# Pooling and latent attention layer, retention layer, final RMS normalisation

A Trainium2 kernel in Tile, and a series of changes to it. Each change is traced through the code, then its result is given.

The kernel keeps 512 tokens of width 1024 on chip, transposed, and runs two layers over them. Each large matmul operand is split into a float32r high part and a low remainder, and `mm3` sums three products in a PSUM tile. The first layer runs a pooling branch and a loop of eight attention heads; the second runs four retention heads whose value and gate products share sums of halves. Tiles come from tags with fixed slot counts in one SBUF pool and one PSUM pool: a tile takes a slot at its first write and gives it back after its last read. Data dependencies, slot order within a tag and a few pinned instructions order the engines.

## The inputs

The reference program's inputs, by name, type and shape:

~~~text
x: float32 [1, 512, 1024]
positions: int32 [1, 512]
a_norm_g: float32 [1, 1024]
a_w_in: float32 [1, 1024, 3648]
a_q_norm_g: float32 [1, 384]
a_w_uq: float32 [1, 384, 1536]
a_kv_norm_g: float32 [1, 128]
a_w_ukv: float32 [1, 128, 2048]
a_pool_w: float32 [1, 4, 256, 256]
a_pool_scale: float32 [1, 1024]
a_w_out: float32 [1, 2048, 1024]
r_norm_g: float32 [1, 1024]
r_w_in: float32 [1, 1024, 6144]
r_decay_fwd: float32 [1, 4]
r_decay_bwd: float32 [1, 4]
r_gn_g: float32 [1, 2048]
r_w_out: float32 [1, 2048, 1024]
final_norm_g: float32 [1024]
~~~

## The kernel

This version passes the check below.

~~~python
import math
from contextlib import ExitStack
import numpy as np
import concourse.bass as bass
import concourse.tile as tile
from concourse import mybir
from concourse._compat import with_exitstack
from concourse.masks import make_identity
F32 = mybir.dt.float32
F32R = mybir.dt.float32r
I32 = mybir.dt.int32
I16 = mybir.dt.int16
AF = mybir.ActivationFunctionType
ALU = mybir.AluOpType
AX = mybir.AxisListType
P = 128
T = 512
DM = 1024
EPS = 1e-6
TWO_PI = 2.0 * math.pi
INV_2PI = 1.0 / TWO_PI
PIECES = (6.28125, 0.0019378662109375, -2.562999725341797e-06, 3.968374073792802e-09)
RND = 12582912.0
PI_LO = 3.1415925
WINDOWS = (2, 4, 8, 16)
PAD = 16
AN, QN, KVN, PSC, RN, GN = 0, 8, 11, 12, 20, 28
NVEC = 44
@with_exitstack
def trunk(ctx: ExitStack, tc: tile.TileContext, x, positions, a_norm_g, a_w_in, a_q_norm_g, a_w_uq,
          a_kv_norm_g, a_w_ukv, a_pool_w, a_pool_scale, a_w_out, r_norm_g, r_w_in, r_decay_fwd,
          r_decay_bwd, r_gn_g, r_w_out, final_norm_g, freqs, edges, x_turned, vectors, out):
    nc = tc.nc
    sb = ctx.enter_context(tc.tile_pool(name="sb", bufs=1))
    ps = ctx.enter_context(tc.tile_pool(name="ps", bufs=1, space=bass.MemoryType.PSUM))
    count = [0]
    BUFS = {"hT": 16, "xT": 8, "y": 8, "V": 8, "qk": 8, "pt": 8, "t": 9, "l1": 13,
            "raw": 4, "wH": 4, "wL": 3, "tw": 2, "x2": 2, "sm": 24}
    PBUFS = {"mm": 4, "sc": 2, "tr": 2}
    def S(tag, shape=(P, T), dt=F32):
        count[0] += 1
        return sb.tile(list(shape), dt, tag=tag, name=f"{tag}_{count[0]}", bufs=BUFS[tag])
    def C(name, shape, dt=F32):
        return sb.tile(list(shape), dt, tag=name, name=name, bufs=1)
    def PS(tag):
        count[0] += 1
        return ps.tile([P, T], F32, tag=tag, name=f"{tag}_{count[0]}", bufs=PBUFS[tag])
    mm = nc.tensor.matmul
    act = nc.scalar.activation
    V = nc.vector
    G = nc.gpsimd
    pin = tc.keep_in_program_order
    def f(ap):
        return ap.bitcast(F32)
    def mm3(pt, lH, lL, rH, rL, st, sp, pin=False):
        i = mm(pt, lhsT=lH, rhs=rH, start=st, stop=False)
        if pin:
            tc.keep_in_program_order(i)
        mm(pt, lhsT=lH, rhs=rL, start=False, stop=False)
        mm(pt, lhsT=lL, rhs=rH, start=False, stop=sp)
    cuts = [None, None]
    def split(src, tag):
        h = S(tag, dt=F32R)
        l = S(tag, dt=F32R)
        cuts[:] = nc.scalar.copy(h, src), V.tensor_sub(l, src, f(h))
        return h, l
    def wunit(src, *dims):
        return wsplit(*wload(src, *dims))
    def wload(src, *dims):
        n = int(np.prod(dims))
        names = "abc"[:len(dims)]
        pat = f"p ({' '.join(names)}) -> p {' '.join(names)}"
        kw = dict(zip(names, dims))
        raw = S("raw", (P, 1024))
        rv = raw[:, :n].rearrange(pat, **kw) if len(dims) > 1 else raw[:, :n]
        if isinstance(src, list):
            for i, one in enumerate(src):
                nc.sync.dma_start(rv[:, :, i], one)
        else:
            nc.sync.dma_start(rv, src)
        return raw, n, pat, kw, len(dims)
    def wsplit(raw, n, pat, kw, nd, cuts=1, then=lambda i: i):
        h = S("wH", (P, 1024), F32R)
        l = S("wL", (P, 1024), F32R)
        for i in range(cuts):
            c = slice(i * n // cuts, (i + 1) * n // cuts)
            then(nc.scalar.copy(h[:, c], raw[:, c]))
            then(V.tensor_sub(l[:, c], raw[:, c], f(h[:, c])))
        if nd > 1:
            return h[:, :n].rearrange(pat, **kw), l[:, :n].rearrange(pat, **kw)
        return h[:, :n], l[:, :n]
    mhalf = C("mhalf", (P, 8))[:, 0:4]
    cols = C("cols", (P, 48))[:, 0:NVEC]
    fq = C("fq", (P, 8))[:, 0:4]
    edge = C("edge", (P, 64))
    dec = C("dec", (P, 8))
    ssq = C("ssq", (P, 16))
    lg = C("lg", (P, 8))
    nlb = C("nlb", (P, 8))
    fsum = C("fsum", (P, 16))
    r2, nr2, r2s = [C(n, (P, 8))[:, 0:4] for n in ("r2", "nr2", "r2s")]
    C("fill", (P, 16))
    w_in = a_w_in[0]
    G.memset(mhalf, -0.5)
    nc.scalar.dma_start(cols, vectors)
    pin(nc.scalar.copy(fsum[:, 0:4], mhalf))
    xT = [S("xT") for _ in range(8)]
    xt = []
    def w_cols(w, c0):
        return wunit(w[:, c0:c0 + P].rearrange("(k p) n -> p k n", p=P), 8, P)
    raws = []
    def load_pair(q):
        raw = S("raw", (P, 1024))
        for i in range(2):
            k = 2 * q + i
            nc.sync.dma_start(xT[k], x_turned[k])
            nc.sync.dma_start(raw[:, i * 384:(i + 1) * 384], w_in[k * P:(k + 1) * P, 0:384])
        raws.append(raw)
    for q in range(3):
        load_pair(q)
    zero = S("t", dt=F32R)
    G.memset(f(zero), 0.0)
    warm = PS("sc")
    for i in range(8):
        mm(warm, lhsT=zero[:, 0:P], rhs=zero, start=True, stop=True)
    ident = C("ident", (P, P))
    make_identity(nc, ident)
    ones = C("ones", (P, P), F32R)
    G.memset(f(ones), 1.0)
    def col(i):
        return cols[:, i:i + 1]
    def pow_mhalf(sums, scale):
        v = S("sm", (P, 4))
        V.tensor_scalar(out=v, in0=sums, scalar1=scale, scalar2=EPS, op0=ALU.mult, op1=ALU.add)
        r = S("sm", (P, 4))
        G.tensor_tensor(out=r, in0=v, in1=mhalf, op=ALU.pow)
        return r
    def token_sums(sq):
        h, l = split(sq, "t")
        pt = PS("tr")
        tc.keep_in_program_order(mm(pt, lhsT=ones, rhs=h, start=True, stop=False))
        mm(pt, lhsT=ones, rhs=l, start=False, stop=True)
        sums = S("sm", (P, 4))
        junk = S("t")
        for t in range(4):
            tk = slice(t * P, (t + 1) * P)
            V.scalar_tensor_tensor(out=junk[:, tk], in0=pt[:, tk], scalar=1.0, in1=ident, op0=ALU.mult,
                                   op1=ALU.mult, accum_out=sums[:, t:t + 1])
        return sums
    def bcast(r, scale=1.0):
        if scale != 1.0:
            rs = S("sm", (P, 4))
            V.tensor_scalar(out=rs, in0=r, scalar1=scale, scalar2=1.0, op0=ALU.mult, op1=ALU.mult)
            r = rs
        rh = S("sm", (P, 4), F32R)
        V.tensor_copy(rh, r)
        rl = S("sm", (P, 4))
        V.tensor_sub(rl, r, f(rh))
        dh = S("t", dt=F32R)
        dl = S("t", dt=F32R)
        for t in range(4):
            tk = slice(t * P, (t + 1) * P)
            V.tensor_scalar(out=dh[:, tk], in0=ident, scalar1=f(rh)[:, t:t + 1], scalar2=1.0,
                            op0=ALU.mult, op1=ALU.mult)
            act(dl[:, tk], ident, AF.Copy, scale=rl[:, t:t + 1])
        pt = PS("tr")
        tc.keep_in_program_order(mm(pt, lhsT=ones, rhs=dh, start=True, stop=False))
        mm(pt, lhsT=ones, rhs=dl, start=False, stop=True)
        return pt
    later = []
    def tick(n):
        for _ in range(min(n, len(later))):
            later.pop(0)()
    def tables(ci, sgn, tag, work):
        r, k, kh, c, s = S(work), S(work), S(work), S(tag), S(tag)
        def ts(out, a, s1, s2, o0, o1):
            later.append(lambda: V.tensor_scalar(out=out, in0=a, scalar1=s1, scalar2=s2, op0=o0, op1=o1))
        def stt(out, a, sc, b, o1=ALU.add):
            later.append(lambda: V.scalar_tensor_tensor(out=out, in0=a, scalar=sc, in1=b, op0=ALU.mult, op1=o1))
        later.append(lambda: pin(V.tensor_scalar(out=r, in0=posf, scalar1=fq[:, ci:ci + 1], scalar2=1.0,
                                                 op0=ALU.mult, op1=ALU.mult)))
        ts(k, r, INV_2PI, RND, ALU.mult, ALU.add)
        ts(k, k, RND, 1.0, ALU.subtract, ALU.mult)
        ts(kh, k, 1.0 / 4096.0, RND, ALU.mult, ALU.add)
        ts(kh, kh, RND, 4096.0, ALU.subtract, ALU.mult)
        stt(k, kh, -1.0, k)
        for part in (kh, k):
            for pc in PIECES[:3]:
                stt(r, part, -pc, r)
        stt(k, kh, 1.0, k)
        stt(r, k, -PIECES[3], r)
        ts(k, r, INV_2PI, RND, ALU.mult, ALU.add)
        ts(k, k, RND, 1.0, ALU.subtract, ALU.mult)
        for pc in PIECES:
            stt(r, k, -pc, r)
        ts(r, r, PI_LO, -PI_LO, ALU.min, ALU.max)
        later.append(lambda: act(s, r, AF.Sin, scale=sgn))
        stt(k, r, -1.0, r, ALU.min)
        later.append(lambda: act(c, k, AF.Sin, bias=fq[:, 3:4]))
        return c, s
    hH, hL = [], []
    held = [PS("mm") for _ in range(3)]
    def x_pair(q):
        wh = S("wH", (P, 1024), F32R)
        wl = S("wL", (P, 1024), F32R)
        for i in range(2):
            k = 2 * q + i
            h = S("hT", dt=F32R)
            l = S("hT", dt=F32R)
            pin(act(h, xT[k], AF.Copy, scale=col(AN + k)))
            c = slice(i * 384, (i + 1) * 384)
            pin(nc.scalar.copy(wh[:, c], raws[q][:, c]))
            pin(V.scalar_tensor_tensor(out=l, in0=xT[k], scalar=col(AN + k), in1=f(h), op0=ALU.mult,
                                       op1=ALU.subtract))
            pin(V.tensor_sub(wl[:, c], raws[q][:, c], f(wh[:, c])))
            hH.append(h)
            hL.append(l)
        return [w[:, :768].rearrange("p (k n) -> p k n", k=2) for w in (wh, wl)]
    us = [x_pair(0)]
    load_pair(3)
    nc.sync.dma_start(fq, freqs)
    posf = S("x2")
    posi = S("V", dt=I32)
    nc.sync.dma_start(posi, positions[0].partition_broadcast(P))
    kv_raw = wload(w_in[:, 384:512].rearrange("(k p) n -> p k n", p=P), 8, P)
    for i in range(8):
        v = S("l1")
        nc.sync.dma_start(v, x[0, i // 2 * P:(i // 2 + 1) * P, i % 2 * T:(i % 2 + 1) * T])
        xt.append(v)
    for q in range(4):
        if q < 3:
            us.append(x_pair(q + 1))
        uH, uL = us[q]
        for k in (2 * q, 2 * q + 1):
            for m in range(3):
                ms = slice(m * P, (m + 1) * P)
                mm3(held[m], uH[:, k % 2, ms], uL[:, k % 2, ms], hH[k], hL[k], k == 0, k == 7)
    pin(V.tensor_copy(posf, posi))
    nc.sync.dma_start(edge, edges.partition_broadcast(P))
    nc.sync.dma_start(dec[:, 0:4], r_decay_fwd[0].partition_broadcast(P))
    nc.sync.dma_start(dec[:, 4:8], r_decay_bwd[0].partition_broadcast(P))
    def gemm_T(w, c0, nm, evac, hH, hL, first=None):
        for m in range(nm):
            uH, uL = wsplit(*first) if first else w_cols(w, c0 + m * P)
            pt = PS("mm")
            for k in range(8):
                mm3(pt, uH[:, k], uL[:, k], hH[k], hL[k], k == 0, k == 7)
            evac(m, pt)
            tick(2)
    cq = []
    def keep_R(m, pt):
        c = S("y")
        V.tensor_mul(c, pt, R)
        cq.append(c)
    for i in range(8):
        act(S("t"), xt[i], AF.Square, accum_out=ssq[:, i:i + 1])
    ss = S("sm", (P, 4))
    V.tensor_reduce(out=ss, in_=ssq[:, 0:8].rearrange("p (t q) -> p t q", q=2), axis=AX.X, op=ALU.add)
    R = C("R", (P, T))
    rp = bcast(pow_mhalf(ss, 1.0 / DM))
    nc.scalar.copy(R, rp)
    for m in range(3):
        keep_R(m, held[m])
    gemm_T(w_in, 384, 1, keep_R, hH, hL, kv_raw)
    raw = S("raw", (P, 1024))
    r3 = raw[:, 0:512].rearrange("p (k n) -> p k n", k=8)
    nc.sync.dma_start(r3, w_in[:, 512:576].rearrange("(k p) n -> p k n", p=P))
    u = S("wH", (P, 1024), F32R)
    u3 = u.rearrange("p (k n) -> p k n", k=8)
    nc.scalar.copy(u3[:, :, 0:64], r3)
    V.tensor_sub(u3[:, :, 64:128], r3, f(u3[:, :, 0:64]))
    krp = PS("sc")
    for k in range(8):
        mm(krp, lhsT=u3[:, k], rhs=hH[k], start=k == 0, stop=False)
        mm(krp, lhsT=u3[:, k], rhs=hL[k], start=False, stop=k == 7)
    def rope_rows(pt, c, s):
        raw = S("t")
        sw = S("t")
        t1 = S("t")
        nc.scalar.copy(raw, pt)
        for b in range(4):
            o = b ^ 1
            nc.sync.dma_start(sw[b * 32:(b + 1) * 32], raw[o * 32:(o + 1) * 32])
        V.tensor_mul(t1, raw, c)
        V.tensor_mul(sw, sw, s)
        V.tensor_add(t1, t1, sw)
        return t1
    kr = S("y")
    low = S("t")
    nc.scalar.copy(low[0:64], krp[64:128])
    V.tensor_add(low[0:64], krp[0:64], low[0:64])
    V.tensor_mul(kr[0:64], low[0:64], R[0:64])
    nc.scalar.copy(kr[64:128], kr[0:64])
    def norm_T(cs, n, gcol, scale):
        sq = S("t")
        act(sq, cs[0], AF.Square)
        for c in cs[1:]:
            s2 = S("t")
            act(s2, c, AF.Square)
            V.tensor_add(sq, sq, s2)
        yield
        r = pow_mhalf(token_sums(sq), 1.0 / n)
        yield
        rb = bcast(r, scale)
        H, L = [], []
        for i, c in enumerate(cs):
            t = S("t")
            V.scalar_tensor_tensor(out=t, in0=c, scalar=col(gcol + i), in1=rb, op0=ALU.mult, op1=ALU.mult)
            h, l = split(t, "l1")
            H.append(h)
            L.append(l)
        yield H, L
    GATE = 1600
    gp = C("gp", (P, 2, T))
    def gate_in(mt):
        def ev(m, pt):
            V.tensor_mul(gp[:, mt % 2], pt, R)
        gemm_T(w_in, GATE + mt * P, 1, ev, hH, hL)
    def gate_pair():
        act(gp, gp, AF.Silu)
    POOL = 576
    W = T + 2 * PAD
    WB = 576
    plu = {}
    def pool_in(gi):
        w = WINDOWS[gi]
        left = w // 2
        right = w - 1 - left
        dd = []
        def pool_ev(m, pt):
            u = S("pt", (P, WB))[:, :W]
            G.memset(u[:, 0:PAD], 0.0)
            G.memset(u[:, PAD + T:], 0.0)
            V.tensor_mul(u[:, PAD:PAD + T], pt, R)
            cur, n, step = u, W, 1
            while step < w:
                nx = S("pt", (P, WB))[:, :W]
                n -= step
                V.tensor_add(nx[:, 0:n], cur[:, 0:n], cur[:, step:step + n])
                cur = nx
                step *= 2
            at = PAD - left
            V.tensor_mul(cur[:, at:at + left], cur[:, at:at + left], edge[:, gi * 16:gi * 16 + left])
            if right:
                V.tensor_mul(cur[:, at + T - right:at + T], cur[:, at + T - right:at + T],
                             edge[:, gi * 16 + 8:gi * 16 + 8 + right])
            d = S("t")
            V.scalar_tensor_tensor(out=d, in0=cur[:, at:at + T], scalar=1.0 / w, in1=u[:, PAD:PAD + T],
                                   op0=ALU.mult, op1=ALU.subtract)
            dd.append(split(d, "qk"))
        gemm_T(w_in, POOL + gi * 256, 2, pool_ev, hH, hL)
        if gi % 2 == 0:
            plu[0] = wunit(a_pool_w[0, gi:gi + 2].rearrange("g (k p) n -> p (g k) n", p=P), 4, 256)
        return dd
    def pool_out(gi, dd, ytag, gated=False):
        plus = plu[0]
        res = []
        if not gated:
            gate_in(8 + gi * 2)
            gate_in(9 + gi * 2)
        gate_pair()
        for m in range(2):
            pt = PS("mm")
            for k in range(2):
                ms = slice(m * P, (m + 1) * P)
                mm3(pt, plus[0][:, (gi % 2) * 2 + k, ms], plus[1][:, (gi % 2) * 2 + k, ms],
                    dd[k][0], dd[k][1], k == 0, k == 1)
            y = S("t")
            V.scalar_tensor_tensor(out=y, in0=pt, scalar=col(PSC + gi * 2 + m), in1=gp[:, m],
                                   op0=ALU.mult, op1=ALU.mult)
            res.append(split(y, ytag))
        return res
    norms = [norm_T(cq[0:3], 384, QN, 192.0 ** -0.5), norm_T(cq[3:4], 128, KVN, 1.0)]
    for n in norms:
        next(n)
    dd = pool_in(0)
    for n in norms:
        next(n)
    gate_in(8)
    (qnH, qnL), (kvH, kvL) = [next(n) for n in norms]
    kvH, kvL = kvH[0], kvL[0]
    gate_in(9)
    ys = pool_out(0, dd, "y", True)
    uq = a_w_uq[0].rearrange("(k p) (h c) -> p k h c", p=P, c=192)
    ukv = a_w_ukv[0].rearrange("p (h c) -> p h c", c=256)
    wout = a_w_out[0]
    def w_out_quarter(kq, ys, evac):
        for mp in range(4):
            uH, uL = wunit(wout[kq * 512:(kq + 1) * 512, mp * 256:(mp + 1) * 256]
                           .rearrange("(k p) n -> p k n", p=P), 4, 256)
            for m2 in range(2):
                pt = PS("mm")
                for k in range(4):
                    mm3(pt, uH[:, k, m2 * P:(m2 + 1) * P], uL[:, k, m2 * P:(m2 + 1) * P],
                        ys[k][0], ys[k][1], k == 0, k == 3)
                evac(mp * 2 + m2, pt)
                tick(3)
    def add_xT(m, pt):
        V.tensor_add(xT[m], pt, xT[m])
    def values(g4):
        uH, uL = wunit(ukv[:, g4 * 4:(g4 + 1) * 4, 128:256], 4, P)
        uH = uH.rearrange("p a b -> p (a b)")
        uL = uL.rearrange("p a b -> p (a b)")
        vH, vL = [], []
        for t in range(4):
            pt = PS("mm")
            tk = slice(t * P, (t + 1) * P)
            mm3(pt, kvH[:, tk], kvL[:, tk], uH, uL, True, True)
            h, l = split(pt, "V")
            vH.append(h)
            vL.append(l)
        return vH, vL
    def q_rope(pair):
        uH, uL = wunit([uq[:, :, 2 * pair + i, 128:192] for i in range(2)], 3, 2, 64)
        pt = PS("mm")
        for k in range(3):
            mm3(pt, uH[:, k].rearrange("p a b -> p (a b)"), uL[:, k].rearrange("p a b -> p (a b)"),
                qnH[k], qnL[k], k == 0, k == 2)
        q = rope_rows(pt, CA, SA)
        s0 = S("l1", dt=F32R)
        s1 = S("l1", dt=F32R)
        nc.scalar.copy(s0[0:64], q[0:64])
        V.tensor_sub(s0[64:128], q[0:64], f(s0[0:64]))
        nc.scalar.copy(s1[64:128], q[64:128])
        V.tensor_sub(s1[0:64], q[64:128], f(s1[64:128]))
        return s0, s1
    knu = {}
    def qk_nope(h):
        uH, uL = wunit(uq[:, :, h, 0:128], 3, P)
        pt = PS("mm")
        for k in range(3):
            mm3(pt, uH[:, k], uL[:, k], qnH[k], qnL[k], k == 0, k == 2)
        q = split(pt, "qk")
        if h % 2 == 0:
            knu[0] = wunit(ukv[:, h:h + 2, 0:128], 2, P)
        uH, uL = knu[0]
        pt = PS("mm")
        mm3(pt, uH[:, h % 2], uL[:, h % 2], kvH, kvL, True, True)
        return q, split(pt, "qk")
    def scores(q, k, st):
        es = []
        for t in range(4):
            tk = slice(t * P, (t + 1) * P)
            pt = PS("sc")
            mm3(pt, q[0][:, tk], q[1][:, tk], k[0], k[1], True, False)
            mm(pt, lhsT=st[:, tk], rhs=KH, start=False, stop=False)
            mm(pt, lhsT=st[:, tk], rhs=KL, start=False, stop=True)
            mx = S("sm", (P, 4))
            V.tensor_reduce(out=mx[:, 0:1], in_=pt, axis=AX.X, op=ALU.max, negate=True)
            e = S("t")
            act(e, pt, AF.Exp, bias=mx[:, 0:1], accum_out=mx[:, 1:2])
            V.reciprocal(mx[:, 2:3], mx[:, 1:2])
            if t % 2:
                act(e, e, AF.Copy, scale=mx[:, 2:3])
            else:
                V.tensor_scalar_mul(e, e, mx[:, 2:3])
            es.append(e)
        return es
    def probs_T(es):
        pH, pL = [], []
        for j in range(4):
            pt = PS("tr")
            for t in range(4):
                nc.tensor.transpose(pt[:, t * P:(t + 1) * P], es[t][:, j * P:(j + 1) * P], ident)
            h, l = split(pt, "pt")
            pH.append(h)
            pL.append(l)
        return pH, pL
    def head_out(pp, vv, hc, g):
        pH, pL = pp
        pt = PS("mm")
        cs = slice(hc * P, (hc + 1) * P)
        for j in range(4):
            mm3(pt, vv[0][j][:, cs], vv[1][j][:, cs], pH[j], pL[j], j == 0, j == 3)
        y = S("t")
        V.tensor_mul(y, pt, g)
        return split(y, "y")
    CA, SA = tables(0, fq[:, 2:3], "l1", "V")
    ys += pool_out(1, pool_in(1), "y")
    w_out_quarter(2, ys, add_xT)
    tick(99)
    kq = rope_rows(kr, CA, SA)
    KH, KL = split(kq, "l1")
    vv = values(0)
    st = q_rope(0)
    qk = qk_nope(0)
    ys = []
    prev = None
    gate_in(0)
    for h in range(8):
        es = scores(qk[0], qk[1], st[h % 2])
        if prev is not None:
            ys.append(head_out(*prev))
        if h == 4:
            vv = values(1)
        if h < 7:
            qk = qk_nope(h + 1)
        if h < 7:
            gate_in(h + 1)
        if h % 2 == 0:
            gate_pair()
        if h == 4:
            w_out_quarter(0, ys, add_xT)
            ys = []
        if h % 2 == 0 and h < 6:
            nst = q_rope(h // 2 + 1)
        if h % 2 == 1:
            st = nst
        prev = (probs_T(es), vv, h % 4, gp[:, h % 2])
    dd2 = pool_in(2)
    ys.append(head_out(*prev))
    ys2 = pool_out(2, dd2, "V") + pool_out(3, pool_in(3), "V")
    cosr, sinr = tables(1, 1.0, "l1", "qk")
    w_out_quarter(1, ys, add_xT)
    tick(99)
    na = S("sm", (P, 8))
    V.scalar_tensor_tensor(out=na, in0=dec, scalar=-1.0, in1=dec, op0=ALU.mult, op1=ALU.min)
    ex = S("sm", (P, 8))
    act(ex, na, AF.Exp)
    den = S("sm", (P, 8))
    V.tensor_scalar(out=den, in0=ex, scalar1=2.0, scalar2=1.0, op0=ALU.add, op1=ALU.mult)
    V.reciprocal(den, den)
    z = S("sm", (P, 8))
    V.tensor_mul(z, ex, den)
    z2 = S("sm", (P, 8))
    V.tensor_mul(z2, z, z)
    acc8 = S("sm", (P, 8))
    V.tensor_scalar(out=acc8, in0=z2, scalar1=1.0 / 19, scalar2=1.0 / 17, op0=ALU.mult, op1=ALU.add)
    for n in range(15, 0, -2):
        V.tensor_mul(acc8, acc8, z2)
        V.tensor_scalar(out=acc8, in0=acc8, scalar1=1.0 / n, scalar2=1.0, op0=ALU.add, op1=ALU.mult)
    V.tensor_mul(acc8, acc8, z)
    V.tensor_scalar(out=lg, in0=dec, scalar1=0.0, scalar2=1.0, op0=ALU.min, op1=ALU.mult)
    V.scalar_tensor_tensor(out=lg, in0=acc8, scalar=-2.0, in1=lg, op0=ALU.mult, op1=ALU.add)
    V.tensor_scalar(out=nlb, in0=lg, scalar1=-1.0, scalar2=1.0, op0=ALU.mult, op1=ALU.mult)
    E = T + 3 * P
    idx = S("l1", (P, 1024), I16)[:, :E]
    idi = S("raw", (P, 1024), I32)[:, :E]
    G.iota(idi, pattern=[[1, E]], base=-3 * P, channel_multiplier=-1)
    G.tensor_copy(idx, idi)
    H2 = T // 2
    forms = [dict() for _ in range(4)]
    hH, hL = [None] * 8, [None] * 8
    wv = r_w_in[0].rearrange("(i two p) n -> p two i n", two=2, p=P)
    def vg_src(h, r, c, i):
        c0 = 4096 - c * 2048 + h * T
        return wv[:, r, 2 * i:2 * i + 2, c0:c0 + T]
    def load(tag, first, *more, then=lambda i: i):
        raw = S(tag, (P, 1024))
        v = raw.rearrange("p (a b) -> p a b", a=2)
        nc.sync.dma_start(v, first)
        for one in more:
            then(G.dma_start(v, one, accum_op=ALU.add))
        return raw
    def first_sums(h, then=lambda i: i):
        return [load("tw", vg_src(h, 0, 0, i), vg_src(h, 0, 1, i), then=then) for i in range(2)]
    tt0 = first_sums(0, pin)
    def close_layer(m, pt):
        V.tensor_add(xT[m], pt, xT[m])
        h = S("hT", dt=F32R)
        l = S("hT", dt=F32R)
        act(h, xT[m], AF.Copy, scale=col(RN + m))
        V.scalar_tensor_tensor(out=l, in0=xT[m], scalar=col(RN + m), in1=f(h), op0=ALU.mult, op1=ALU.subtract)
        hH[m], hL[m] = h, l
        for i, name in enumerate((("A11", "A21"), ("A12", "A22"))[m % 2]):
            forms[m // 2][name] = (h[:, i * H2:(i + 1) * H2], l[:, i * H2:(i + 1) * H2])
    w_out_quarter(3, ys2, close_layer)
    def sums_of_halves(i):
        e, o = S("t"), S("t")
        for z, m in ((e, 2 * i), (o, 2 * i + 1)):
            act(z, xT[m], AF.Copy, scale=col(RN + m))
        z3, z4 = S("t"), S("t")
        one, two = slice(0, H2), slice(H2, T)
        V.tensor_sub(z3[:, one], o[:, two], e[:, two])
        V.tensor_sub(z4[:, one], e[:, one], e[:, two])
        V.scalar_tensor_tensor(out=z3[:, two], in0=z3[:, one], scalar=-1.0, in1=e[:, one],
                               op0=ALU.mult, op1=ALU.subtract)
        V.scalar_tensor_tensor(out=z4[:, two], in0=o[:, one], scalar=-1.0, in1=z3[:, two],
                               op0=ALU.mult, op1=ALU.subtract)
        spare = ["l1"] * 6 + ["x2"] * 2
        for z, names in ((z3, ("S1", "S2")), (z4, ("S3", "S4"))):
            hl = []
            for j in range(2):
                tag = "pt" if z is z3 else spare[2 * i + j]
                hl.append(S(tag, dt=F32R))
            h, l = hl
            nc.scalar.copy(h, z)
            V.tensor_sub(l, z, f(h))
            for j, name in enumerate(names):
                forms[i][name] = (h[:, j * H2:(j + 1) * H2], l[:, j * H2:(j + 1) * H2])
    def decay(h):
        e = gp.rearrange("p a b -> p (a b)")[:, :E]
        V.tensor_scalar(out=e, in0=idx, scalar1=nlb[:, 4 + h:5 + h], scalar2=1.0, op0=ALU.mult, op1=ALU.mult)
        V.scalar_tensor_tensor(out=e, in0=idx, scalar=lg[:, h:h + 1], in1=e, op0=ALU.mult, op1=ALU.min)
        act(e, e, AF.Exp)
        return [e[:, (3 - j) * P:(3 - j) * P + T] for j in range(4)]
    wr = r_w_in[0]
    wo = r_w_out[0]
    acc = [[None] * 2 for _ in range(4)]
    ss2 = S("sm", (P, 8))
    def residual(hf):
        pts = [PS(tag) for tag in ("tr", "tr", "sc", "sc")]
        for t in range(4):
            for k in range(4):
                nc.tensor.transpose(pts[t][:, k * P:(k + 1) * P], xT[hf * 4 + k][:, t * P:(t + 1) * P], ident)
        yield
        for t in range(4):
            acc[t][hf] = S("xT")
            nc.scalar.copy(acc[t][hf], pts[t])
        yield
        for t in range(4):
            act(S("t"), acc[t][hf], AF.Square, accum_out=ss2[:, hf * 4 + t:hf * 4 + t + 1])
        yield
    def qk_gemm(c0, n=2, then=None):
        pts = []
        def ev(m, pt):
            pts.append(pt)
            if then and m == 0:
                then()
        gemm_T(wr, c0, n, ev, hH, hL)
        return pts
    def rope_pair(pts, tag):
        a, b, c, d = S("t"), S("t"), S("t"), S("t")
        V.tensor_mul(a, pts[0], cosr)
        V.tensor_mul(c, pts[0], sinr)
        V.tensor_mul(b, pts[1], sinr)
        V.tensor_mul(d, pts[1], cosr)
        V.tensor_sub(a, a, b)
        V.tensor_add(c, c, d)
        return split(a, tag), split(c, tag)
    def vg(h, tt=None, behind=((), ()), mid=None):
        tags = dict(X=("mm", "mm"), Z=("mm", "tr"), Y=("mm", "sc"))
        ps_ = {n: [PS(t) for t in tt] for n, tt in tags.items()}
        def product(name, a, ws, first):
            for i in range(2):
                wh, wl = S("wH", (P, 1024), F32R), S("wL", (P, 1024), F32R)
                nc.scalar.copy(wh, ws[i])
                V.tensor_sub(wl, ws[i], f(wh))
                last = i == 1
                for p in range(2):
                    o = ps_[a][p]
                    for k2 in range(2):
                        c = slice(k2 * T, (k2 + 1) * T)
                        lh, ll = (x[:, p * P:(p + 1) * P] for x in forms[2 * i + k2][name])
                        mm(o, lhsT=lh, rhs=wh[:, c], start=first and i == 0 and k2 == 0, stop=False,
                           skip_group_check=True)
                        mm(o, lhsT=lh, rhs=wl[:, c], start=False, stop=False, skip_group_check=True)
                        mm(o, lhsT=ll, rhs=wh[:, c], start=False, stop=last and k2 == 1, skip_group_check=True)
        vv = [None] * 4
        gs = [None] * 4
        def value(t, src):
            sm = S("sm", (P, 4))
            act(src, src, AF.Copy, scale=nr2[:, t:t + 1], accum_out=sm[:, 0:1])
            V.tensor_scalar(out=sm[:, 1:2], in0=sm[:, 0:1], scalar1=-1.0 / T, scalar2=1.0, op0=ALU.mult, op1=ALU.mult)
            hh = S("V", dt=F32R)
            ll = S("V", dt=F32R)
            act(hh, src, AF.Identity, bias=sm[:, 1:2])
            V.scalar_tensor_tensor(out=ll, in0=src, scalar=sm[:, 1:2], in1=f(hh), op0=ALU.add, op1=ALU.subtract)
            vv[t] = (hh, ll)
        rng = range(2)
        def src(r, c, i):
            return vg_src(h, r, c, i)
        b11 = [load("raw", src(0, 0, i)) for i in rng]
        if tt is None:
            tt = first_sums(h)
        with ExitStack() as queue:
            for i in behind[0]:
                queue.enter_context(tc.issue_after(i.ins))
            product("A11", "X", b11, True)
        if mid:
            mid()
        p1 = [S("t") for _ in rng]
        for p in rng:
            nc.scalar.copy(p1[p], ps_["X"][p])
        b22 = [load("raw", src(1, 1, i)) for i in rng]
        with ExitStack() as queue:
            for i in behind[1]:
                queue.enter_context(tc.issue_after(i.ins))
            product("S1", "Z", tt, True)
        v = [S("t") for _ in rng]
        for p in rng:
            V.tensor_add(v[p], ps_["Z"][p], p1[p])
        t3 = [load("raw", src(0, 1, i), src(1, 1, i), then=pin) for i in rng]
        for i in rng:
            V.tensor_add(tt[i], tt[i], b22[i])
        product("S4", "Z", b22, False)
        b21 = [load("raw", src(1, 0, i)) for i in rng]
        product("S2", "Y", tt, True)
        u2 = [S("t") for _ in rng]
        for p in rng:
            V.tensor_add(u2[p], ps_["Y"][p], p1[p])
            V.tensor_add(u2[p], ps_["Z"][p], u2[p])
            value(p, u2[p])
        for i in rng:
            V.tensor_add(tt[i], tt[i], b21[i])
        product("S3", "Y", t3, False)
        for p in rng:
            V.tensor_add(v[p], ps_["Y"][p], v[p])
            value(2 + p, v[p])
        product("A12", "X", b21, False)
        for p in rng:
            gs[p] = S("l1")
            act(gs[p], ps_["X"][p], AF.Silu, scale=r2[:, p:p + 1])
        product("A22", "Y", tt, False)
        for p in rng:
            c = S("l1")
            V.tensor_add(c, ps_["Y"][p], p1[p])
            act(c, c, AF.Silu, scale=r2[:, 2 + p:3 + p])
            gs[2 + p] = c
        return vv, gs
    def r_scores(q, k, ds, tag):
        ss = []
        for j in range(4):
            tk = slice(j * P, (j + 1) * P)
            pt = PS("sc")
            for i in range(2):
                mm3(pt, k[i][0][:, tk], k[i][1][:, tk], q[i][0], q[i][1], i == 0, i == 1, i == 0 and j == 0)
            s = S("t")
            V.scalar_tensor_tensor(out=s, in0=pt, scalar=r2s[:, j:j + 1], in1=ds[j], op0=ALU.mult, op1=ALU.mult)
            ss.append(split(s, tag))
        return ss
    def r_head_out(ss, vv, gs, tag):
        ys = []
        sq = S("sm", (P, 4))
        def turn(t):
            pt = PS("tr")
            for m in range(4):
                nc.tensor.transpose(pt[:, m * P:(m + 1) * P], gs[t][:, m * P:(m + 1) * P], ident)
            ys.append(split(pt, tag))
        for t in range(4):
            tk = slice(t * P, (t + 1) * P)
            pt = PS("mm")
            for j in range(4):
                mm3(pt, ss[j][0][:, tk], ss[j][1][:, tk], vv[j][0], vv[j][1], j == 0, j == 3)
            V.tensor_mul(gs[t], pt, gs[t])
            act(S("t"), pt, AF.Square, scale=r2[:, t:t + 1], accum_out=sq[:, t:t + 1])
            if t:
                turn(t - 1)
        return ys, sq, lambda: turn(3)
    def out_scale(sq):
        rs = pow_mhalf(sq, 1.0 / T)
        V.tensor_mul(rs, rs, r2)
        return rs
    def out_weights(h, i, hf):
        raw = wload(wo[h * T + i * 256:h * T + (i + 1) * 256, hf * T:(hf + 1) * T]
                    .rearrange("(k p) n -> p k n", p=P), 2, T)[0]
        wh, wl = S("wH", (P, 1024), F32R), S("wL", (P, 1024), F32R)
        for k in range(2):
            g = col(GN + h * 4 + i * 2 + k)
            c = slice(k * T, (k + 1) * T)
            act(wh[:, c], raw[:, c], AF.Copy, scale=g)
            V.scalar_tensor_tensor(out=wl[:, c], in0=raw[:, c], scalar=g, in1=f(wh[:, c]),
                                   op0=ALU.mult, op1=ALU.subtract)
        return wh, wl
    def r_out(h, ys, rs, last=False, mid=None):
        for hf in range(2):
            us = [out_weights(h, i, hf) for i in range(2)]
            for t in range(4):
                n = 2 if last and hf == 1 and t == 3 else 1
                for c in range(n):
                    cs = slice(c * T // n, (c + 1) * T // n)
                    pt = PS("mm")
                    for k in range(4):
                        ks = slice(k * P, (k + 1) * P)
                        w = slice((k % 2) * T + cs.start, (k % 2) * T + cs.stop)
                        mm3(pt[:, :T // n], ys[t][0][:, ks], ys[t][1][:, ks], us[k // 2][0][:, w],
                            us[k // 2][1][:, w], k == 0, k == 3)
                    if mid and hf == 0 and t == 0:
                        mid()
                    a = acc[t][hf][:, cs]
                    V.scalar_tensor_tensor(out=a, in0=pt[:, :T // n], scalar=rs[:, t:t + 1], in1=a,
                                           op0=ALU.mult, op1=ALU.add)
                    if last:
                        finish(t, hf, c, n)
    gF = []
    scaled = {}
    mean = {}
    def finish(t, hf, c, n):
        cs = slice(c * T // n, (c + 1) * T // n)
        a = acc[t][hf][:, cs]
        junk = S("t")
        at = 8 + c if n > 1 else hf * 4 + t
        if n > 1 and c == n - 1:
            V.scalar_tensor_tensor(out=junk[:, cs], in0=a, scalar=1.0, in1=a, op0=ALU.mult, op1=ALU.mult,
                                   accum_out=fsum[:, at:at + 1])
        else:
            act(junk[:, cs], a, AF.Square, accum_out=fsum[:, at:at + 1])
        if c == 0:
            scaled[t, hf] = S("t")
        if c == n - 1 and n > 1:
            i = V.scalar_tensor_tensor(out=mean[t][:, 0:1], in0=fsum[:, at:at + 1], scalar=1.0 / DM,
                                       in1=mean[t][:, 0:1], op0=ALU.mult, op1=ALU.add)
            with tc.issue_after(i.ins):
                V.tensor_mul(scaled[t, hf][:, cs], a, gF[hf][:, cs])
        else:
            V.tensor_mul(scaled[t, hf][:, cs], a, gF[hf][:, cs])
        if hf == 0:
            mean[t] = S("sm", (P, 4))
            V.tensor_scalar(out=mean[t][:, 0:1], in0=fsum[:, at:at + 1], scalar1=1.0 / DM, scalar2=EPS,
                            op0=ALU.mult, op1=ALU.add)
            return
        if c < n - 1 or n == 1:
            V.scalar_tensor_tensor(out=mean[t][:, 0:1], in0=fsum[:, at:at + 1], scalar=1.0 / DM,
                                   in1=mean[t][:, 0:1], op0=ALU.mult, op1=ALU.add)
        if c == n - 1:
            scale_out(t)
    def scale_out(t):
        s1 = mean[t][:, 2:3]
        G.tensor_tensor(out=s1, in0=mean[t][:, 0:1], in1=mhalf[:, 0:1], op=ALU.pow)
        def part(t, i, engine, queue):
            b, s = scaled[t, i], mean[t][:, 2:3]
            if engine is nc.scalar:
                act(b, b, AF.Copy, scale=s)
            else:
                engine.tensor_scalar(out=b, in0=b, scalar1=s, scalar2=1.0, op0=ALU.mult, op1=ALU.mult)
            queue.dma_start(out[0, t * P:(t + 1) * P, i * T:(i + 1) * T], b)
        if t < 3:
            part(t, 0, G, nc.sync)
        if t < 2:
            part(t, 1, G, nc.sync)
        if t == 3:
            part(2, 1, nc.scalar, nc.sync)
            part(3, 0, V, nc.sync)
            part(3, 1, nc.scalar, nc.scalar)
    pend = None
    for h in range(4):
        A, B = ("qk", "y") if h % 2 == 0 else ("y", "qk")
        if h == 0:
            res = [residual(0), residual(1)]
            next(res[0])
            pq = qk_gemm(0, 1)
            sums_of_halves(0)
            sums_of_halves(1)
            next(res[0])
            pq += qk_gemm(P, 1)
            pk = qk_gemm(1024, 1)
            sums_of_halves(2)
            sums_of_halves(3)
            q = rope_pair(pq, A)
            rotated = list(cuts)
            next(res[0])
            for _ in range(3):
                next(res[1])
        else:
            pq = qk_gemm(h * 256, then=pend[2])
            pk = qk_gemm(1024 + h * 256, 1)
            rs = out_scale(pend[1])
            q = rope_pair(pq, A)
        k = rope_pair(pk + qk_gemm(1024 + h * 256 + P, 1), A)
        if h == 0:
            rotated = (rotated, list(cuts))
            with tc.issue_after(cuts[1].ins):
                V.tensor_add(ss2[:, 0:4], ss2[:, 0:4], ss2[:, 4:8])
                V.tensor_copy(r2, pow_mhalf(ss2[:, 0:4], 1.0 / DM))
            V.tensor_scalar(out=nr2, in0=r2, scalar1=-1.0, scalar2=1.0, op0=ALU.mult, op1=ALU.mult)
            V.tensor_scalar(out=r2s, in0=r2, scalar1=0.0625, scalar2=1.0, op0=ALU.mult, op1=ALU.mult)
        else:
            r_out(h - 1, pend[0], rs)
        if h == 0:
            ss = []
            vv, gs = vg(h, tt0, rotated, lambda: ss.extend(r_scores(q, k, decay(0), B)))
        else:
            ss = r_scores(q, k, decay(h), B)
            vv, gs = vg(h)
        pend = r_head_out(ss, vv, gs, A)
    for i in range(2):
        gt = S("y" if A == "qk" else "qk")
        nc.scalar.dma_start(gt, final_norm_g[i * T:(i + 1) * T].partition_broadcast(P))
        gF.append(gt)
    rs = out_scale(pend[1])
    r_out(3, pend[0], rs, last=True, mid=pend[2])
_INS = ['x', 'positions', 'a_norm_g', 'a_w_in', 'a_q_norm_g', 'a_w_uq', 'a_kv_norm_g', 'a_w_ukv',
        'a_pool_w', 'a_pool_scale', 'a_w_out', 'r_norm_g', 'r_w_in', 'r_decay_fwd', 'r_decay_bwd',
        'r_gn_g', 'r_w_out', 'final_norm_g']
def _constants():
    def inv(dim):
        e = (np.arange(0, dim, 2, dtype=np.float32) / np.float32(dim)).astype(np.float64)
        return (np.float32(1.0) / np.power(10000.0, e).astype(np.float32)).astype(np.float32)
    p = np.arange(P)
    freqs = np.stack([inv(64)[p % 32], inv(256)[p], np.where(p % 64 < 32, -1.0, 1.0),
                      np.full(P, math.pi / 2)], axis=1).astype(np.float32)
    edges = np.ones((4, 2, 8), np.float32)
    for g, w in enumerate(WINDOWS):
        left = w // 2
        right = w - 1 - left
        for i in range(left):
            edges[g, 0, i] = w / (i + right + 1)
        for i in range(right):
            edges[g, 1, i] = w / (left + right - i)
    return freqs, edges.reshape(64)
def kernel(**inputs):
    import concourse.bacc as _bacc
    from concourse.bass_utils import run_bass_kernel_spmd as _run
    nc = _bacc.Bacc("TRN2", target_bir_lowering=False, num_devices=1, dynamic_dma_scratch_size=1024)
    arrays, args = {}, []
    given = {n: np.ascontiguousarray(inputs[n]) for n in _INS}
    given['freqs'], given['edges'] = _constants()
    given['x_turned'] = np.ascontiguousarray(given['x'][0].T).reshape(8, P, T)
    given['vectors'] = np.ascontiguousarray(np.concatenate(
        [given[n].reshape(-1, P) for n in ('a_norm_g', 'a_q_norm_g', 'a_kv_norm_g', 'a_pool_scale', 'r_norm_g',
                                           'r_gn_g')]).T)
    for name, a in given.items():
        arrays[f"in_{name}_dram"] = a
        args.append(nc.dram_tensor(f"in_{name}_dram", a.shape, mybir.dt.from_np(a.dtype), kind="ExternalInput").ap())
    args.append(nc.dram_tensor("out_0_dram", (1, T, DM), F32, kind="ExternalOutput").ap())
    with tile.TileContext(nc) as tc:
        trunk(tc, *args)
    r = _run(nc, [arrays], core_ids=[0])
    return r.results[0]["out_0_dram"]
~~~

## The check

Each version is built for the chip and then run in the instruction-level simulator with its race detector on. The run must end, and the outputs must be finite and agree with the reference within bounds. A version can fail by a data race (a PSUM bank conflict among them), a semaphore race, a deadlock, NaN or inf, wrong values, a read of memory that it has not written, or a refusal by the build. The simulator fills memory that was never written with NaN and refuses most reads of bytes that still belong to an earlier tile. Tile gives a tile its slot at its first write; tiles of one tag take their slots in the order in which the code first writes them, while other ready work may be reordered; a deadlock over slots is found when the kernel is built.

## Change 1, to the kernel above

~~~diff
--- before.py
+++ after.py
@@ -256,7 +256,7 @@
         act(S("t"), xt[i], AF.Square, accum_out=ssq[:, i:i + 1])
     ss = S("sm", (P, 4))
     V.tensor_reduce(out=ss, in_=ssq[:, 0:8].rearrange("p (t q) -> p t q", q=2), axis=AX.X, op=ALU.add)
-    R = C("R", (P, T))
+    R = S("x2")
     rp = bcast(pow_mhalf(ss, 1.0 / DM))
     nc.scalar.copy(R, rp)
     for m in range(3):
@@ -424,6 +424,11 @@
         nc.scalar.copy(s1[64:128], q[64:128])
         V.tensor_sub(s1[0:64], q[64:128], f(s1[64:128]))
         return s0, s1
+    def swapped(s0, s1):
+        sw = S("x2", dt=F32R)
+        nc.scalar.copy(sw[64:128], f(s0[0:64]))
+        nc.scalar.copy(sw[0:64], f(s1[64:128]))
+        return s0, s1, sw
     knu = {}
     def qk_nope(h):
         uH, uL = wunit(uq[:, :, h, 0:128], 3, P)
@@ -437,14 +442,23 @@
         pt = PS("mm")
         mm3(pt, uH[:, h % 2], uL[:, h % 2], kvH, kvL, True, True)
         return q, split(pt, "qk")
-    def scores(q, k, st):
+    def scores(q, k, st, h):
         es = []
+        halves = (st[h % 2], st[2]) if h % 2 == 0 else (st[2], st[h % 2])
+        pts = [None] * 4
         for t in range(4):
             tk = slice(t * P, (t + 1) * P)
-            pt = PS("sc")
-            mm3(pt, q[0][:, tk], q[1][:, tk], k[0], k[1], True, False)
-            mm(pt, lhsT=st[:, tk], rhs=KH, start=False, stop=False)
-            mm(pt, lhsT=st[:, tk], rhs=KL, start=False, stop=True)
+            if t % 2 == 0:
+                pts[t] = PS("sc")
+            pt = pts[t]
+            mm3(pt, q[0][:, tk], q[1][:, tk], k[0], k[1], t % 2 == 0, False)
+            mm(pt, lhsT=st[h % 2][:, tk], rhs=KH, start=False, stop=t % 2 == 1)
+            if t % 2 == 0:
+                pts[t + 1] = PS("sc")
+                for u in range(2):
+                    rows = slice(u * 64, (u + 1) * 64)
+                    mm(pts[t + u], lhsT=halves[u][rows, (t + u) * P:(t + u + 1) * P], rhs=KL[rows], start=u == 1,
+                       stop=u == 0)
             mx = S("sm", (P, 4))
             V.tensor_reduce(out=mx[:, 0:1], in_=pt, axis=AX.X, op=ALU.max, negate=True)
             e = S("t")
@@ -482,13 +496,13 @@
     kq = rope_rows(kr, CA, SA)
     KH, KL = split(kq, "l1")
     vv = values(0)
-    st = q_rope(0)
+    st = swapped(*q_rope(0))
     qk = qk_nope(0)
     ys = []
     prev = None
     gate_in(0)
     for h in range(8):
-        es = scores(qk[0], qk[1], st[h % 2])
+        es = scores(qk[0], qk[1], st, h)
         if prev is not None:
             ys.append(head_out(*prev))
         if h == 4:
@@ -505,7 +519,7 @@
         if h % 2 == 0 and h < 6:
             nst = q_rope(h // 2 + 1)
         if h % 2 == 1:
-            st = nst
+            st = swapped(*nst) if h < 7 else None
         prev = (probs_T(es), vv, h % 4, gp[:, h % 2])
     dd2 = pool_in(2)
     ys.append(head_out(*prev))
~~~

The change moves `R` from its own buffer into tag `x2`, adds a half-swapped query tile `sw` there, and pairs the `KL` score products as 64-row matmuls. Two things are to be checked: whether the two `x2` slots serve `posf`, `R` and each `sw` over their lifetimes, and whether `s0` and `s1` can both hold `l1` slots until `swapped` has read them.

Tag `x2` has 2 slots. `pin(V.tensor_copy(posf, posi))` takes one and `nc.scalar.copy(R, rp)` the other. `R` is last read by `gate_in(15)` in the fourth pooling group, and `posf` by `tables(1, 1.0, "l1", "qk")`; both stand behind the head loop. So `nc.scalar.copy(sw[64:128], f(s0[0:64]))` finds no free slot.

Head 0 opens `pts[1]` with the matmul that reads `sw[64:128]`. Without it the second `e` is never written, `probs_T(es)` and head 0's `head_out` cannot finish, and `gp[:, 0]` stays in use. `gate_in(2)` must overwrite `gp[:, 0]`, so the later reads of `R` never come. The `qk` tiles of heads 0 and 1 fill all 8 slots, so `r` in `tables(1, ...)` is never written and `posf` stays too.

In `l1`, `qnH`/`qnL` hold 6 slots, `kvH`/`kvL` 2, `CA`/`SA` 2 and `KH`/`KL` 2. `s0` takes the thirteenth. `s1` waits for `s0`, whose readers `swapped` and head 0's `scores` both wait for `sw`. The circle is closed.

Verdict: it deadlocks.

Result: the version deadlocked.

~~~text
DeadlockException: Deadlock detected!
Tile tw_1078_4646 (needed by I-4647, InstDMACopy from kernel.py::565) is waiting for a slot of tag 'tw' of pool 'sb' (bufs=2); all of that tag's slots are held by tw_770_3323, tw_771_3326.
Tile l1_249_1108 (needed by I-1111, InstTensorCopy from kernel.py::424) is waiting for a slot of tag 'l1' of pool 'sb' (bufs=13); all of that tag's slots are held by l1_132_578, l1_133_579, l1_135_584, l1_136_585, l1_138_590, l1_139_591, l1_146_613, l1_147_614, l1_163_679, l1_164_680, l1_224_1037, l1_225_1038, l1_248_1107.
Tile x2_250_1113 (needed by I-1114, InstTensorCopy from kernel.py::429) is waiting for a slot of tag 'x2' of pool 'sb' (bufs=2); all of that tag's slots are held by x2_24_141, x2_62_298.
[cut]
~~~

## Change 2, to the kernel above

~~~diff
--- before.py
+++ after.py
@@ -424,6 +424,11 @@
         nc.scalar.copy(s1[64:128], q[64:128])
         V.tensor_sub(s1[0:64], q[64:128], f(s1[64:128]))
         return s0, s1
+    def swapped(s0, s1):
+        sw = S("x2", dt=F32R)
+        nc.scalar.copy(sw[64:128], f(s0[0:64]))
+        nc.scalar.copy(sw[0:64], f(s1[64:128]))
+        return s0, s1, sw
     knu = {}
     def qk_nope(h):
         uH, uL = wunit(uq[:, :, h, 0:128], 3, P)
@@ -437,14 +442,23 @@
         pt = PS("mm")
         mm3(pt, uH[:, h % 2], uL[:, h % 2], kvH, kvL, True, True)
         return q, split(pt, "qk")
-    def scores(q, k, st):
+    def scores(q, k, st, h):
         es = []
+        halves = (st[h % 2], st[2]) if h % 2 == 0 else (st[2], st[h % 2])
+        pts = [None] * 4
         for t in range(4):
             tk = slice(t * P, (t + 1) * P)
-            pt = PS("sc")
-            mm3(pt, q[0][:, tk], q[1][:, tk], k[0], k[1], True, False)
-            mm(pt, lhsT=st[:, tk], rhs=KH, start=False, stop=False)
-            mm(pt, lhsT=st[:, tk], rhs=KL, start=False, stop=True)
+            if t % 2 == 0:
+                pts[t] = PS("sc")
+            pt = pts[t]
+            mm3(pt, q[0][:, tk], q[1][:, tk], k[0], k[1], t % 2 == 0, False)
+            mm(pt, lhsT=st[h % 2][:, tk], rhs=KH, start=False, stop=t % 2 == 1)
+            if t % 2 == 0:
+                pts[t + 1] = PS("sc")
+                for u in range(2):
+                    rows = slice(u * 64, (u + 1) * 64)
+                    mm(pts[t + u], lhsT=halves[u][rows, (t + u) * P:(t + u + 1) * P], rhs=KL[rows], start=u == 1,
+                       stop=u == 0)
             mx = S("sm", (P, 4))
             V.tensor_reduce(out=mx[:, 0:1], in_=pt, axis=AX.X, op=ALU.max, negate=True)
             e = S("t")
@@ -482,13 +496,13 @@
     kq = rope_rows(kr, CA, SA)
     KH, KL = split(kq, "l1")
     vv = values(0)
-    st = q_rope(0)
+    st = swapped(*q_rope(0))
     qk = qk_nope(0)
     ys = []
     prev = None
     gate_in(0)
     for h in range(8):
-        es = scores(qk[0], qk[1], st[h % 2])
+        es = scores(qk[0], qk[1], st, h)
         if prev is not None:
             ys.append(head_out(*prev))
         if h == 4:
@@ -505,7 +519,7 @@
         if h % 2 == 0 and h < 6:
             nst = q_rope(h // 2 + 1)
         if h % 2 == 1:
-            st = nst
+            st = swapped(*nst) if h < 7 else None
         prev = (probs_T(es), vv, h % 4, gp[:, h % 2])
     dd2 = pool_in(2)
     ys.append(head_out(*prev))
~~~

The change adds a half-swapped query tile `sw` in tag `x2` and replaces the full-height `KL` score matmuls by paired 64-row ones over two `sc` tiles. Two things are to be checked: whether `s0`, `s1` and `sw` can hold their `l1` and `x2` slots together when `scores` needs them, and whether each `sc` tile's first matmul alone carries `start=True` and every product is summed once.

`sw[64:128]` is copied from `s0[0:64]` alone, and `sw[0:64]` from `s1[64:128]` alone. Of 13 `l1` slots, `qnH`/`qnL` hold 6, `kvH`/`kvL` 2, `CA`/`SA` 2 and `KH`/`KL` 2, and `s0` takes the last. Head 0 reads `s0` and rows 64:128 of `sw`, nothing of `s1`, so it runs while `s1` waits. Then `s1` takes the freed slot, fills `sw[0:64]`, and head 1 reads both. In `x2`, `posf` holds one slot; the other passes from each `sw` to the next after the odd head.

For even `t`, `mm3` opens `pts[t]` and `u == 0` closes it. `u == 1` opens `pts[t + 1]`; the next pass adds `mm3` with start False and the closing `KH` product. Each tile gets five matmuls and one start. A tile is one 2 KiB bank, which is what a start clears by the Trainium skill, "PSUM — Partial Sum Buffer", so its partner is untouched. `kr[64:128]` repeats `kr[0:64]`, so either half of `KL` meets the query's high part once; only low times low is left out.

Verdict: it passes the check.

Result: the version passed the check.

## Change 3, on top of change 2

~~~diff
--- before.py
+++ after.py
@@ -34,7 +34,7 @@
     sb = ctx.enter_context(tc.tile_pool(name="sb", bufs=1))
     ps = ctx.enter_context(tc.tile_pool(name="ps", bufs=1, space=bass.MemoryType.PSUM))
     count = [0]
-    BUFS = {"hT": 16, "xT": 8, "y": 8, "V": 8, "qk": 8, "pt": 8, "t": 9, "l1": 13,
+    BUFS = {"hT": 16, "xT": 8, "y": 8, "V": 8, "qk": 8, "pt": 8, "t": 9, "l1": 14,
             "raw": 4, "wH": 4, "wL": 3, "tw": 2, "x2": 2, "sm": 24}
     PBUFS = {"mm": 4, "sc": 2, "tr": 2}
     def S(tag, shape=(P, T), dt=F32):
~~~

The change raises the slot count of tag `l1` from 13 to 14 and leaves all else as it was. Two things are to be checked: whether all pools, with one more 2 KiB tile per partition, fit in the SBUF left beside the DMA scratch, and whether the `l1` tiles live during the head loop leave slots for `s0` and `s1` until `swapped` has read them.

Each tag's slots are as large as its largest tile. The 2 KiB tags are `hT` 16, `xT` 8, `y` 8, `V` 8, `qk` 8, `t` 9, `l1` 14 and `x2` 2: 73 tiles, 149,504 bytes per partition. `pt` holds 8 tiles of 576 floats, 18,432 bytes. `raw`, `wH`, `wL` and `tw` are 13 tiles of 4 KiB, 53,248 bytes. `sm` adds 24 times 32, 768 bytes.

The single buffers follow: `gp` 4,096, `R` 2,048, `ident` and `ones` 512 each, and 896 for the small ones from `mhalf` to `fill`. The sum is 230,016 bytes. The Trainium skill, "SBUF — State Buffer", gives 224 KiB active per partition, 229,376 bytes, before any DMA scratch is taken. The pool is 640 bytes too large even then.

In `l1`, `qnH`/`qnL`, `kvH`/`kvL`, `CA`/`SA` and `KH`/`KL` hold 12 slots, so 14 would seat `s0` and `s1` together. That place holds, but pool `sb` cannot be placed in memory.

Verdict: the build refuses it.

Result: the version was refused by the build.

~~~text
ValueError: Not enough space for pool "sb" with 224.625 kb per partition, max_allocated=0 in MemoryType.SB. There was 222.8740234375 kb per partition left
  Pool allocated at kernel.py:34
  line 921, in kernel: trunk(tc, *args)
~~~

## Change 4, on top of change 2

~~~diff
--- before.py
+++ after.py
@@ -256,7 +256,7 @@
         act(S("t"), xt[i], AF.Square, accum_out=ssq[:, i:i + 1])
     ss = S("sm", (P, 4))
     V.tensor_reduce(out=ss, in_=ssq[:, 0:8].rearrange("p (t q) -> p t q", q=2), axis=AX.X, op=ALU.add)
-    R = C("R", (P, T))
+    R = S("x2")
     rp = bcast(pow_mhalf(ss, 1.0 / DM))
     nc.scalar.copy(R, rp)
     for m in range(3):
@@ -423,11 +423,9 @@
         V.tensor_sub(s0[64:128], q[0:64], f(s0[0:64]))
         nc.scalar.copy(s1[64:128], q[64:128])
         V.tensor_sub(s1[0:64], q[64:128], f(s1[64:128]))
-        return s0, s1
-    def swapped(s0, s1):
-        sw = S("x2", dt=F32R)
-        nc.scalar.copy(sw[64:128], f(s0[0:64]))
-        nc.scalar.copy(sw[0:64], f(s1[64:128]))
+        sw = S("l1", dt=F32R)
+        nc.scalar.copy(sw[64:128], q[0:64])
+        nc.scalar.copy(sw[0:64], q[64:128])
         return s0, s1, sw
     knu = {}
     def qk_nope(h):
@@ -496,7 +494,7 @@
     kq = rope_rows(kr, CA, SA)
     KH, KL = split(kq, "l1")
     vv = values(0)
-    st = swapped(*q_rope(0))
+    st = q_rope(0)
     qk = qk_nope(0)
     ys = []
     prev = None
@@ -519,7 +517,7 @@
         if h % 2 == 0 and h < 6:
             nst = q_rope(h // 2 + 1)
         if h % 2 == 1:
-            st = swapped(*nst) if h < 7 else None
+            st = nst
         prev = (probs_T(es), vv, h % 4, gp[:, h % 2])
     dd2 = pool_in(2)
     ys.append(head_out(*prev))
~~~

The change moves `R` into tag `x2` and has `q_rope` build `sw` itself, from `q`, in tag `l1` instead of `x2`. Two things are to be checked: whether 13 `l1` slots let `s0`, `s1` and `sw` be written before `scores` must read `s0` and `sw` together, and whether `posf` and `R` free their `x2` slots before `sums_of_halves` writes that tag.

Tag `l1` has 13 slots. `qnH`/`qnL` hold 6 and `kvH`/`kvL` 2 until `qk_nope(7)`, `CA`/`SA` 2 until `q_rope(3)`, and `KH`/`KL` 2 until the last `scores`. `s0` takes the thirteenth. `s1` is next in the tag, at `nc.scalar.copy(s1[64:128], q[64:128])`, and `sw` comes behind it.

Head 0 opens `pts[1]` with the matmul that reads `sw[64:128]`; the following `st[h % 2][:, tk]` product into that tile reads `s0`. So `s0` is kept until `sw` exists, `sw` waits behind `s1`, and `s1` waits for the slot of `s0`. The 12 others cannot leave: head 0's second `e` is unwritten, so the later `t` tiles of `q_rope(3)` wait behind it. Head 0's `qk` tiles stay, and with head 1's they fill all 8 slots, which stops `qk_nope(2)`. The circle is closed.

In `x2`, `posf` ends at `tables(1, ...)` and `R` at `gate_in(15)`, both before `sums_of_halves(3)` writes that tag, and neither read needs an `x2` tile. That place holds.

Verdict: it deadlocks.

Result: the version deadlocked.

~~~text
DeadlockException: Deadlock detected!
Tile tw_1078_4646 (needed by I-4647, InstDMACopy from kernel.py::563) is waiting for a slot of tag 'tw' of pool 'sb' (bufs=2); all of that tag's slots are held by tw_770_3323, tw_771_3326.
Tile l1_249_1108 (needed by I-1111, InstTensorCopy from kernel.py::424) is waiting for a slot of tag 'l1' of pool 'sb' (bufs=13); all of that tag's slots are held by l1_132_578, l1_133_579, l1_135_584, l1_136_585, l1_138_590, l1_139_591, l1_146_613, l1_147_614, l1_163_679, l1_164_680, l1_224_1037, l1_225_1038, l1_248_1107.
Tile tr_308_1346 (needed by I-1347, InstMatmult from kernel.py::476) is waiting for a slot of tag 'tr' of pool 'ps' (bufs=2); all of that tag's slots are held by tr_302_1328, tr_305_1337.
[cut]
~~~

## Change 5, on top of change 2

~~~diff
--- before.py
+++ after.py
@@ -34,7 +34,7 @@
     sb = ctx.enter_context(tc.tile_pool(name="sb", bufs=1))
     ps = ctx.enter_context(tc.tile_pool(name="ps", bufs=1, space=bass.MemoryType.PSUM))
     count = [0]
-    BUFS = {"hT": 16, "xT": 8, "y": 8, "V": 8, "qk": 8, "pt": 8, "t": 9, "l1": 13,
+    BUFS = {"hT": 16, "xT": 8, "y": 8, "V": 8, "qk": 8, "pt": 8, "t": 9, "l1": 14,
             "raw": 4, "wH": 4, "wL": 3, "tw": 2, "x2": 2, "sm": 24}
     PBUFS = {"mm": 4, "sc": 2, "tr": 2}
     def S(tag, shape=(P, T), dt=F32):
@@ -423,11 +423,9 @@
         V.tensor_sub(s0[64:128], q[0:64], f(s0[0:64]))
         nc.scalar.copy(s1[64:128], q[64:128])
         V.tensor_sub(s1[0:64], q[64:128], f(s1[64:128]))
-        return s0, s1
-    def swapped(s0, s1):
-        sw = S("x2", dt=F32R)
-        nc.scalar.copy(sw[64:128], f(s0[0:64]))
-        nc.scalar.copy(sw[0:64], f(s1[64:128]))
+        sw = S("l1", dt=F32R)
+        nc.scalar.copy(sw[64:128], q[0:64])
+        nc.scalar.copy(sw[0:64], q[64:128])
         return s0, s1, sw
     knu = {}
     def qk_nope(h):
@@ -496,7 +494,7 @@
     kq = rope_rows(kr, CA, SA)
     KH, KL = split(kq, "l1")
     vv = values(0)
-    st = swapped(*q_rope(0))
+    st = q_rope(0)
     qk = qk_nope(0)
     ys = []
     prev = None
@@ -519,7 +517,7 @@
         if h % 2 == 0 and h < 6:
             nst = q_rope(h // 2 + 1)
         if h % 2 == 1:
-            st = swapped(*nst) if h < 7 else None
+            st = nst
         prev = (probs_T(es), vv, h % 4, gp[:, h % 2])
     dd2 = pool_in(2)
     ys.append(head_out(*prev))
~~~

The change raises tag `l1` to 14 slots and has `q_rope` build `sw` there, directly from `q`, in place of `swapped`. Two things are to be checked: whether the `l1` slots left by the long-lived tiles let `s0`, `s1` and `sw` be written before `scores` reads `s0` with `sw`, and whether all pools with the extra `l1` tile fit in the available SBUF.

In `l1`, `qnH`/`qnL` hold 6 slots, `kvH`/`kvL` 2, `CA`/`SA` 2 and `KH`/`KL` 2. With 14 slots, `s0` and `s1` take the last two and `sw` would be the fifteenth tile. Head 0's `scores` needs `sw[64:128]` to open `pts[1]`, and `s0` and `s1` are kept until heads 0 and 1 have read them. That is a circle, but slots are scheduled only on leaving the `tile.TileContext` block. Pool `sb` belongs to `ctx` of `trunk`, so its size is settled earlier, when `trunk` returns.

The size per partition is as follows. The 2 KiB tags, `l1` at 14 among them, count 73 tiles, 149,504 bytes. `pt` takes 8 times 2,304, 18,432; `raw`, `wH`, `wL` and `tw` take 13 times 4,096, 53,248; `sm` takes 768. `gp`, `R`, `ident` and `ones` add 7,168, and the small buffers 896. The sum is 230,016 bytes against 229,376 in 224 KiB, with no scratch yet deducted. The pool does not fit, and the build ends there.

Verdict: the build refuses it.

Result: the version was refused by the build.

~~~text
ValueError: Not enough space for pool "sb" with 224.625 kb per partition, max_allocated=0 in MemoryType.SB. There was 222.8740234375 kb per partition left
  Pool allocated at kernel.py:34
  line 919, in kernel: trunk(tc, *args)
~~~
